# A change to a kernel

A Trainium2 kernel in Tile. Each change is traced through the code before it is run; then its result is given, and at the end why.

## The inputs

From the reference program:

~~~python
D_MODEL = 1024
BATCH = 1
SEQ = 256
DEPTH = 2
GRID_W = 64
CTX_LEN = 256
N_MIXERS = 2
N_HEADS = 16
N_KV_HEADS = 4
HEAD_DIM = D_MODEL // N_HEADS
GROUP = N_HEADS // N_KV_HEADS
Q_DIM = N_HEADS * HEAD_DIM
KV_DIM = N_KV_HEADS * HEAD_DIM
WINDOW = 128
BLOCK = 128
ROPE_THETA = 10000.0
ROPE_QUARTER = HEAD_DIM // 4
CONV_WIDTH = 3
D_FF = 2816
N_MOD = 9
RMS_EPS = 1e-6
NEG_INF = -1e30
HALF_STEP = 0.5
kernel_name = 'hybrid_shortconv_swa_macaron_dit'
_drawn_inputs = setup_inputs
def setup_inputs(seed: int = 0) -> dict:
    key = jax.random.key(seed)
    ks = jax.random.split(key, 16)
    n_conv = (DEPTH + 1) // N_MIXERS
    n_attn = DEPTH // N_MIXERS
    def w(k, shape, fan_in, gain=1.0):
        return gain * fan_in ** -0.5 * jax.random.normal(k, shape, jnp.float32)
    return {
        'x': jax.random.normal(ks[0], (BATCH, SEQ, D_MODEL), jnp.float32),
        'c': jax.random.normal(ks[1], (BATCH, D_MODEL), jnp.float32),
        'ctx': jax.random.normal(ks[2], (BATCH, CTX_LEN, D_MODEL), jnp.float32),
        'c_ctx': jax.random.normal(ks[3], (D_MODEL,), jnp.float32),
        'w_mod': w(ks[4], (DEPTH, D_MODEL, N_MOD * D_MODEL), D_MODEL, 0.5),
        'b_mod': 0.02 * jax.random.normal(ks[5], (DEPTH, N_MOD * D_MODEL), jnp.float32),
        'norm_g': 1.0 + 0.05 * jax.random.normal(ks[6], (DEPTH, 6, D_MODEL), jnp.float32),
        'ffn_w_gu': w(ks[7], (DEPTH, 2, D_MODEL, 2 * D_FF), D_MODEL),
        'ffn_w_down': w(ks[8], (DEPTH, 2, D_FF, D_MODEL), D_FF),
        'conv_w_in': w(ks[9], (n_conv, D_MODEL, 3 * D_MODEL), D_MODEL),
        'conv_w': w(ks[10], (n_conv, CONV_WIDTH, D_MODEL), CONV_WIDTH),
        'conv_w_out': w(ks[11], (n_conv, D_MODEL, D_MODEL), D_MODEL),
        'attn_w_qkv': w(ks[12], (n_attn, D_MODEL, Q_DIM + 2 * KV_DIM), D_MODEL),
        'attn_w_o': w(ks[13], (n_attn, Q_DIM, D_MODEL), Q_DIM),
        'attn_sink': 0.5 * jax.random.normal(ks[14], (n_attn, N_HEADS), jnp.float32),
    }
def setup_inputs(seed=0):
    import zlib
    import numpy as np
    out = dict(_drawn_inputs(seed))
    spreads = {}
    factors = {'attn_sink': 8.0}
    for name, (base, spread) in spreads.items():
        noise = np.random.default_rng([zlib.crc32(name.encode()), seed]).standard_normal(out[name].shape)
        drawn = base * np.exp(spread * noise) if base else spread * noise
        out[name] = __import__('jax').numpy.asarray(drawn.astype(out[name].dtype))
    for name, factor in factors.items():
        out[name] = (out[name] * factor).astype(out[name].dtype)
    return out
~~~

## The kernel

This version passes the check below.

~~~python
from contextlib import ExitStack
import numpy as np
import concourse.bass as bass
import concourse.bacc as bacc
import concourse.tile as tile
from concourse import mybir
from concourse.bass_utils import run_bass_kernel_spmd
from concourse.masks import make_identity
F32 = mybir.dt.float32
F32R = mybir.dt.float32r
BF16 = mybir.dt.bfloat16
AF = mybir.ActivationFunctionType
ALU = mybir.AluOpType
AX = mybir.AxisListType
P = 128
D = 1024
KT = D // P
S = 256
N = 2 * S
DFF = 2816
FT = DFF // P
CHUNKS = ((0, 8), (8, 15), (15, 22))
HQ, HKV, HD = 16, 4, 64
GRID_W = 64
EPS = 1e-6
SLOT = 8
RING = 8
RAW = 3
HEAD = 4
AT = (2.3, 3.6, 14.5, 15.7)
X = slice(0, S)
Z = slice(S, N)
ALL = slice(0, N)
MODS = [(0, 1, 1), (0, 0, 1), (0, 2, 1), (0, 4, 1), (0, 3, 1), (0, 5, 1), (0, 7, 1), (0, 6, 1), (0, 8, 1),
        (1, 1, 1), (1, 0, 1), (1, 2, 1), (1, 4, 1), (1, 3, 1), (1, 5, 0), (1, 7, 0), (1, 6, 0), (1, 8, 0)]
def q_perm():
    heads = []
    for t in range(8):
        p, j = divmod(t, 4)
        heads += [8 * p + j, 8 * p + 4 + j]
    return np.concatenate([np.arange(h * HD, (h + 1) * HD) for h in heads])
def tiles_of(w):
    k, m = w.shape
    return w.reshape(k // P, P, m // P, P).transpose(2, 0, 1, 3)
def slots_of(seq):
    n = seq.shape[0]
    return seq.reshape(n // SLOT, SLOT, P, P).transpose(0, 2, 1, 3).reshape(n // SLOT, P, SLOT * P)
def ffn_slots(w_gu, w_down):
    gu = tiles_of(w_gu)
    dn = tiles_of(w_down)
    out = []
    for a, b in CHUNKS:
        out.append(slots_of(np.stack([gu[a:b], gu[FT + a:FT + b]], 1).reshape(-1, P, P)))
        out.append(slots_of(dn[:, a:b].reshape(-1, P, P)))
    return out
def lay_out(i):
    f = np.float32
    w = []
    w += ffn_slots(i["ffn_w_gu"][0, 0], i["ffn_w_down"][0, 0])
    ci = tiles_of(i["conv_w_in"][0]).reshape(3, 8, KT, P, P)
    w.append(slots_of(ci[[1, 2, 0]].transpose(1, 0, 2, 3, 4).reshape(-1, P, P)))
    w.append(slots_of(tiles_of(i["conv_w_out"][0]).reshape(-1, P, P)))
    w += ffn_slots(i["ffn_w_gu"][0, 1], i["ffn_w_down"][0, 1])
    w += ffn_slots(i["ffn_w_gu"][1, 0], i["ffn_w_down"][1, 0])
    qkv = i["attn_w_qkv"][0]
    pm = q_perm()
    w.append(slots_of(tiles_of(np.concatenate([qkv[:, pm], qkv[:, D:D + 256]], 1)).reshape(-1, P, P)))
    v = qkv[:, D + 256:].reshape(2, 4, P, 256).transpose(0, 2, 1, 3).reshape(2, P, 1024)
    w.append(v)
    w.append(slots_of(tiles_of(i["attn_w_o"][0][pm]).reshape(-1, P, P)))
    w += ffn_slots(i["ffn_w_gu"][1, 1], i["ffn_w_down"][1, 1])
    wst = np.concatenate(w, 0)
    wm = i["w_mod"].reshape(2, D, 9, D).transpose(0, 2, 3, 1)
    wm = np.stack([wm[l, c] for l, c, _ in MODS]).reshape(len(MODS), KT, P, D)
    wm[0] = wm[0].reshape(D, D).T.reshape(KT, P, D)
    bm = i["b_mod"].reshape(2, 9, KT, P)
    bm = np.stack([bm[l, c] for l, c, _ in MODS]).transpose(2, 0, 1)
    ng = i["norm_g"].reshape(12, KT, P).transpose(2, 0, 1)
    cw = i["conv_w"][0].reshape(3, KT, P).transpose(2, 0, 1)
    xz = np.concatenate([i["x"][0], i["ctx"][0]], 0).reshape(N, KT, P).transpose(2, 1, 0)
    d = np.arange(HD)
    axis, half, quar = d // 32, (d // 16) % 2, d % 16
    tok = np.arange(S)
    inv = f(10000.0) ** (-(np.arange(16, dtype=f)) / f(16))
    pos = np.stack([(tok // GRID_W).astype(f), (tok % GRID_W).astype(f)])
    ang = pos[axis] * inv[quar][:, None]
    cos = np.tile(np.cos(ang), (2, 1)).astype(f)
    sin = np.tile(np.sin(ang), (2, 1)).astype(f)
    rot = np.zeros((P, P), f)
    for o in range(P):
        if half[o % HD] == 0:
            rot[o + 16, o] = -1.0
        else:
            rot[o - 16, o] = 1.0
    a = np.arange(P)
    m0 = np.where(a[None, :] <= a[:, None], 0.0, -1e30).astype(f)
    m1 = np.where(a[:, None] <= a[None, :], 0.0, -1e30).astype(f)
    cst = np.concatenate([cos, sin, cos * f(HD ** -0.5), sin * f(HD ** -0.5), rot, m0, m1], 1)
    cc = np.stack([i["c"].reshape(D), i["c_ctx"].reshape(D)])
    cp = cc.reshape(2, KT, P).transpose(2, 1, 0)
    vec = np.concatenate([cp.reshape(P, -1), bm.reshape(P, -1), ng.reshape(P, -1), cw.reshape(P, -1)], 1)
    arrays = dict(xz=xz, wst=wst, wmd=wm.reshape(-1, P, D), vec=vec, cst=cst, cc=cc.reshape(1, 2 * D),
                  snk=i["attn_sink"].reshape(1, HQ))
    return {k: np.ascontiguousarray(a) for k, a in arrays.items()}
class Kernel:
    def __init__(self, ctx, tc, a):
        self.tc, self.nc, self.a = tc, tc.nc, a
        nc = self.nc
        ent = ctx.enter_context
        self.cp = ent(tc.tile_pool(name="cp", bufs=1))
        self.ring = ent(tc.tile_pool(name="ring", bufs=RING))
        self.wk = ent(tc.tile_pool(name="wk", bufs=2))
        self.ps = ent(tc.tile_pool(name="ps", bufs=4, space=bass.MemoryType.PSUM))
        self.st = ent(tc.tile_pool(name="st", bufs=2, space=bass.MemoryType.PSUM))
        self.ut = ent(tc.tile_pool(name="ut", bufs=2, space=bass.MemoryType.PSUM))
        self.slot_at = 0
        self.slots = {}
        self.mod_at = 0
        self.mods = {}
        self.mod_due = None
        self.all_raw = 1 << 30
        cp = self.cp
        crow = []
        for v in range(2):
            t = self.ring.tile([1, D], F32, name="crow", tag="wmd", bufs=2)
            nc.sync.dma_start(out=t, in_=a["cc"][:, v * D:(v + 1) * D])
            crow.append(t)
        nvec = a["vec"].shape[1]
        self.vec = cp.tile([P, nvec], F32, name="vec")
        nc.sync.dma_start(out=self.vec, in_=a["vec"])
        n0 = 2 * KT
        nb = n0 + len(MODS) * KT
        self.bm = lambda m: self.vec[:, n0 + m * KT:n0 + (m + 1) * KT]
        self.g = lambda l, j: self.vec[:, nb + (6 * l + j) * KT:nb + (6 * l + j + 1) * KT]
        self.cw = lambda j, m: self.vec[:, nb + 96 + j * KT + m:nb + 96 + j * KT + m + 1]
        self.xra = cp.tile([P, KT, N], F32, name="xr")
        self.xr = [self.xra[:, k] for k in range(KT)]
        nc.sync.dma_start(out=self.xra[:, :, X], in_=a["xz"][:, :, X])
        self.ones = cp.tile([P, P], F32, name="ones")
        nc.gpsimd.memset(self.ones, 1.0)
        self.mean = cp.tile([P, 1], F32, name="mean")
        nc.gpsimd.memset(self.mean, 1.0 / D)
        self.mhalf = cp.tile([P, 2], F32, name="mhalf")
        nc.gpsimd.memset(self.mhalf, -0.5)
        self.ident = cp.tile([P, P], F32, name="ident")
        make_identity(nc, self.ident)
        self.sp = cp.tile([P, KT, 2], F32, name="sp")
        nc.scalar.activation(self.sp.rearrange("p k v -> p (k v)"), self.vec[:, 0:n0], AF.Silu)
        self.sc = [cp.tile([P, D], F32, name=f"sc{v}", tag=f"sc{v}") for v in range(2)]
        self.crow = crow
    def silu_rows(self, v):
        nc = self.nc
        for q in range(2):
            b = self.bank()
            nc.tensor.matmul(b, self.ones[0:1, :], self.crow[v][:, q * 512:(q + 1) * 512], start=True, stop=True)
            nc.scalar.activation(self.sc[v][:, q * 512:(q + 1) * 512], b, AF.Silu)
    def load(self):
        nc, s = self.nc, self.slot_at
        spare = s >= self.all_raw and s % 5 > 2
        self.slot_at += 1
        raw = self.ring.tile([P, SLOT * P], F32, name="raw", **(dict(tag="wmd", bufs=2) if spare else dict(tag="raw", bufs=RAW)))
        sub = nc.gpsimd if s < 4 else nc.vector
        nc.sync.dma_start(out=raw, in_=self.a["wst"][s])
        hi = self.ring.tile([P, SLOT * P], F32R, name="whi", tag="whi")
        lo = self.ring.tile([P, SLOT * P], F32R, name="wlo", tag="wlo")
        nc.scalar.activation(hi, raw, AF.Copy)
        sub.tensor_tensor(lo, raw, hi.bitcast(F32), ALU.subtract)
        return hi, lo
    def wtile(self, base, i):
        s, j = divmod(i, SLOT)
        s += base
        if s not in self.slots:
            assert s == self.slot_at, (s, self.slot_at)
            self.slots = {q: v for q, v in self.slots.items() if q > s - 12}
            self.slots[s] = self.load()
        hi, lo = self.slots[s]
        return hi[:, j * P:(j + 1) * P], lo[:, j * P:(j + 1) * P]
    def mod_fetch(self):
        m, j = divmod(self.mod_at, KT)
        self.mod_at += 1
        wt = self.ring.tile([P, D], F32, name="wmd", tag="wmd", bufs=2)
        self.nc.sync.dma_start(out=wt, in_=self.a["wmd"][m * KT + j])
        self.mod_due = (m, j, wt)
    def mod_step(self, last=False):
        nc = self.nc
        due = self.mod_due
        self.mod_due = None
        if not last:
            self.mod_fetch()
        if due is None:
            return
        m, j, wt = due
        l, c, both = MODS[m]
        if j == 0:
            self.mods[l, c] = [self.cp.tile([P, KT], F32, name=f"mod{l}_{c}_{v}") for v in range(1 + both)]
        for v in range(1 + both):
            self.dot(wt, v, self.bm(m)[:, j:j + 1], self.mods[l, c][v][:, j:j + 1])
        if j == KT - 1:
            for v in range(1 + both):
                t = self.mods[l, c][v]
                if c % 3 == 1:
                    nc.vector.scalar_tensor_tensor(t, t, 1.0, self.g(l, c // 3 * 2), ALU.add, ALU.mult)
                elif c % 3 == 2:
                    nc.vector.scalar_tensor_tensor(t, t, 1.0 if c == 5 else 0.5, self.g(l, c // 3 * 2 + 1),
                                                   ALU.mult, ALU.mult)
    def dot(self, wt, v, b, out):
        junk = self.wk.tile([P, D], BF16, name="junk", tag="junk", bufs=1)
        self.keep(self.nc.vector.tensor_tensor_reduce(junk, wt, self.sc[v], 1.0, b, ALU.mult, ALU.add, out))
    def keep(self, inst):
        self.tc.stamp_issue_order_token(inst.ins, "kept")
    def mods_until(self, n):
        while self.mod_at < n * KT:
            self.mod_step()
        if self.mod_due is not None:
            self.mod_step(True)
    def rms_of(self, parts):
        nc = self.nc
        prb = self.st.tile([P, 512], F32, name="prb", tag="st")
        pst = prb[:, S:S + 2]
        last = len(parts) - 1
        for t in range(2):
            for i, q in enumerate(parts):
                nc.tensor.matmul(pst[:, t:t + 1], q[:, t * P:(t + 1) * P], self.mean, start=i == 0, stop=i == last)
        ms = self.wk.tile([P, 2], F32, name="ms", tag="ms")
        nc.vector.tensor_scalar(ms, pst, EPS, None, ALU.add)
        r = self.wk.tile([P, 2], F32, name="rr", tag="rr")
        nc.gpsimd.tensor_tensor(r, ms, self.mhalf, ALU.pow)
        return prb, r
    def spread(self, prb, r):
        for t in range(2):
            self.nc.tensor.matmul(prb[:, t * P:(t + 1) * P], r[:, t:t + 1].to_broadcast([P, P]), self.ident,
                                  start=True, stop=True)
        return prb[:, :S]
    def half_bank(self):
        return self.ut.tile([P, 512], F32, name="ut", tag="ut")[:, :S]
    def new_h(self):
        self.h = [(self.cp.tile([P, N], F32R, name=f"hh{k}", tag=f"hh{k}"),
                   self.cp.tile([P, N], F32R, name=f"hl{k}", tag=f"hl{k}")) for k in range(KT)]
    def norms(self, v, y, parts, nxt, fold):
        nc = self.nc
        sl = (X, Z)[v]
        pr = self.rms_of(parts)
        yield
        r = self.spread(*pr)
        rb = r.rearrange("p (a s) -> p a s", a=1).to_broadcast([P, 2, S])
        for k in range(0, KT, 2):
            u = self.ut.tile([P, 512], F32, name="ut", tag="ut").rearrange("p (a s) -> p a s", a=2)
            xk = self.xra[:, k:k + 2, sl]
            nc.vector.tensor_mul(u, y[:, k:k + 2, sl], rb)
            nc.vector.tensor_add(xk, xk, u)
            if nxt is None:
                nc.sync.dma_start(out=self.a["out"][k:k + 2].rearrange("k p s -> p k s"), in_=xk)
                continue
            if k == 0:
                acc = sq = self.wk.tile([P, 2, S], F32, name="acc", tag="junk", bufs=1)
            else:
                sq = self.wk.tile([P, 2, S], F32, name="sq", tag="sq")
            nc.scalar.activation(sq, xk, AF.Square)
            if 0 < k < KT - 2:
                nc.gpsimd.tensor_tensor(acc, acc, sq, ALU.add)
        if nxt is None:
            return
        if fold:
            nc.vector.tensor_add(acc, acc, sq)
            nc.vector.tensor_add(acc[:, 0], acc[:, 0], acc[:, 1])
            parts = [acc[:, 0]]
        else:
            parts = [acc[:, 0], acc[:, 1], sq[:, 0], sq[:, 1]]
        yield
        pr = self.rms_of(parts)
        yield
        l, j = nxt
        a, sh = self.mods[l, 3 * j + 1][v], self.mods[l, 3 * j][v]
        r = self.spread(*pr)
        for k in range(KT):
            t = self.half_bank()
            hi, lo = self.h[k]
            nc.vector.scalar_tensor_tensor(t, self.xr[k][:, sl], a[:, k:k + 1], r, ALU.mult, ALU.mult)
            nc.scalar.activation(hi[:, sl], t, AF.Identity, bias=sh[:, k:k + 1])
            nc.vector.scalar_tensor_tensor(lo[:, sl], t, sh[:, k:k + 1], hi[:, sl].bitcast(F32), ALU.add,
                                           ALU.subtract)
    @staticmethod
    def weave(works, chain=None, at=()):
        at, t = list(at), 0.0
        for w in works:
            for us in w:
                t += us
                while at and t >= at[0]:
                    at.pop(0)
                    next(chain, None)
        for _ in chain or ():
            pass
    def groups(self, jobs, sl, rhs, base):
        nc = self.nc
        n = sl.stop - sl.start
        last = len(rhs) - 1
        for i, (rhi, rlo) in enumerate(rhs):
            for pt, w in jobs:
                whi, wlo = self.wtile(base, w + i)
                nc.tensor.matmul(pt[:, :n], whi, rhi[:, sl], start=i == 0, stop=False)
                nc.tensor.matmul(pt[:, :n], wlo, rhi[:, sl], start=False, stop=False)
                nc.tensor.matmul(pt[:, :n], whi, rlo[:, sl], start=False, stop=i == last)
            yield 3 * len(jobs) * n / 2350
    def bank(self):
        return self.ps.tile([P, 512], F32, name="mm", tag="mm")
    def hilo(self, pair, sl, src, sub=None, keep=False):
        hi, lo = pair
        self.nc.scalar.activation(hi[:, sl], src, AF.Copy)
        i = (sub or self.nc.vector).tensor_tensor(lo[:, sl], src, hi[:, sl].bitcast(F32), ALU.subtract)
        if keep:
            self.keep(i)
    def new_act(self, n):
        return [(self.cp.tile([P, N], F32R, name=f"ah{k}", tag=f"ah{k}"),
                 self.cp.tile([P, N], F32R, name=f"al{k}", tag=f"al{k}")) for k in range(n)]
    def new_y(self):
        return self.cp.tile([P, KT, N], F32, name="y", tag="y")
    def gate_up(self, sl, base, ms, act):
        nc = self.nc
        n = sl.stop - sl.start
        banks = [self.bank() for _ in range(2 * len(ms))]
        tiles = [(2 * m + q) * KT for m in ms for q in range(2)]
        if len(ms) == 1 and sl is ALL:
            for b, w in zip(banks, tiles):
                yield from self.groups([(b, w)], sl, self.h, base)
        else:
            for w in tiles:
                self.wtile(base, w)
            yield from self.groups(list(zip(banks, tiles)), sl, self.h, base)
        for i, m in enumerate(ms):
            pg, pu = banks[2 * i:2 * i + 2]
            sg = self.wk.tile([P, N], F32, name="sg", tag="tmp", bufs=3)
            nc.scalar.activation(sg[:, :n], pg[:, :n], AF.Silu)
            pr = self.wk.tile([P, N], F32, name="pr", tag="tmp", bufs=3)
            self.keep(nc.vector.tensor_mul(pr[:, :n], pu[:, :n], sg[:, :n]))
            self.hilo(act[m], sl, pr[:, :n], keep=True)
    def project(self, sl, base, m, nk, act, y, part, fin=None, fold=True):
        nc = self.nc
        n = sl.stop - sl.start
        p = self.bank()
        assert len(act) == nk
        yield from self.groups([(p, m * nk)], sl, act, base)
        ym = y[:, m, sl]
        if part in ("first", "only"):
            nc.scalar.activation(ym, p[:, :n], AF.Copy)
        else:
            self.keep(nc.vector.tensor_add(ym, ym, p[:, :n]))
        if part in ("last", "only"):
            parts, coef = fin
            if m == 0:
                parts.append(self.wk.tile([P, S], F32, name="accy", tag="accy0" if sl is X else "accy1", bufs=1))
                sq = parts[0]
            else:
                sq = self.wk.tile([P, S], F32, name="sqy", tag="sqy")
            nc.scalar.activation(sq, ym, AF.Square)
            if m == KT - 1 and not fold:
                parts.append(sq)
            elif m > 0:
                nc.gpsimd.tensor_tensor(parts[0], parts[0], sq, ALU.add)
            nc.scalar.activation(ym, ym, AF.Copy, scale=coef[:, m:m + 1])
    def tail(self, l, j, xz, base, nk, act, y, part, nxt):
        coef = self.mods[l, 3 * j + 2]
        parts = [[], []]
        if nxt is not None:
            self.new_h()
        works = [[self.project(sl, base, m, nk, act, y, part, (parts[v], coef[v]), xz) for m in range(KT)]
                 for v, sl in enumerate((X, Z)[:1 + xz])]
        self.weave(works[0])
        x = self.norms(0, y, parts[0], nxt, xz)
        if not xz:
            for _ in x:
                pass
            return None
        self.weave(works[1], x, AT)
        return self.norms(1, y, parts[1], nxt, True)
    def pacer(self, nmods, njobs):
        todo = nmods * KT - self.mod_at
        state = [0, 0]
        def pace(weight=1):
            state[0] += weight
            while state[1] < min(todo, -(-todo * state[0] // njobs)):
                self.mod_step()
                state[1] += 1
        return pace
    def ffn(self, l, j, xz, nxt, nmods, pending):
        first = l == 0 and j == 0
        base = 0 if first else self.slot_at
        y = self.new_y()
        full = ALL if xz else X
        pace = self.pacer(nmods, 2 * (22 - (2 if first else HEAD)) + 16)
        for ci, (a, b) in enumerate(CHUNKS):
            nk = b - a
            act = self.new_act(nk)
            m0 = 0
            if ci == 0:
                if first:
                    m0 = 2
                    self.weave([self.gate_up(ALL, base, range(m0), act)])
                elif xz:
                    m0 = HEAD
                    self.weave([self.gate_up(X, base, [m], act) for m in range(m0)], pending, AT)
                    self.weave([self.gate_up(Z, base, [m], act) for m in range(m0)])
            for m in range(m0, nk):
                self.weave([self.gate_up(full, base, [m], act)])
                pace(2)
            base += 2 * nk
            part = ("first", "mid", "last")[ci]
            if ci < 2:
                for m in range(KT):
                    self.weave([self.project(full, base, m, nk, act, y, part)])
                    pace()
            else:
                self.mods_until(nmods)
                rest = self.tail(l, j, xz, base, nk, act, y, part, nxt)
            base += nk
        return rest
    def conv(self, l, nxt, nmods, pending):
        nc = self.nc
        base = self.slot_at
        act = self.new_act(KT)
        y = self.new_y()
        pace = self.pacer(nmods, KT - 2)
        def mix(sl, m, cg, u, b):
            n = sl.stop - sl.start
            hs = slice(sl.start // S, sl.stop // S)
            nh = n // S
            cs = self.wk.tile([P, N], F32, name="sg", tag="tmp", bufs=3)
            nc.scalar.activation(cs[:, :n], cg[:, :n], AF.Copy)
            cu = self.wk.tile([P, 2, S + 2], F32, name="cu", tag="sq")
            nc.gpsimd.memset(cu[:, hs, 0:1], 0.0)
            nc.gpsimd.memset(cu[:, hs, S + 1:S + 2], 0.0)
            v3 = lambda t: t[:, :n].rearrange("p (h s) -> p h s", h=nh)
            nc.vector.tensor_mul(cu[:, hs, 1:S + 1], v3(u), v3(cs))
            t = self.wk.tile([P, N], F32, name="pr", tag="tmp", bufs=3)
            nc.scalar.activation(v3(t), cu[:, hs, 0:S], AF.Identity, scale=self.cw(0, m))
            nc.vector.scalar_tensor_tensor(v3(t), cu[:, hs, 1:S + 1], self.cw(1, m), v3(t), ALU.mult, ALU.add)
            nc.vector.scalar_tensor_tensor(v3(t), cu[:, hs, 2:S + 2], self.cw(2, m), v3(t), ALU.mult, ALU.add)
            nc.vector.tensor_mul(t[:, :n], b[:, :n], t[:, :n])
            self.hilo(act[m], sl, t[:, :n])
        def channel(sl, m):
            ps = [self.bank() for _ in range(3)]
            jobs = [(p, (3 * m + q) * KT) for q, p in enumerate(ps)]
            if sl is ALL:
                for q in jobs:
                    yield from self.groups([q], sl, self.h, base)
            else:
                for _, w in jobs:
                    self.wtile(base, w)
                yield from self.groups(jobs, sl, self.h, base)
            mix(sl, m, *ps)
        m0 = 2
        self.weave([channel(X, m) for m in range(m0)], pending, AT)
        self.weave([channel(Z, m) for m in range(m0)])
        for m in range(m0, KT):
            self.weave([channel(ALL, m)])
            pace()
        base += 3 * KT
        self.mods_until(nmods)
        return self.tail(l, 1, True, base, KT, act, y, "only", nxt)
    def attention(self, l, nxt, nmods, pending):
        nc, cp, wk = self.nc, self.cp, self.wk
        base = self.slot_at
        act = [(cp.tile([P, N], F32R, name=f"ah{k}", tag=f"ah{k}"),
                cp.tile([P, N], F32R, name=f"al{k}", tag=f"al{k}")) for k in range(KT)]
        rt = self.ring.tile([P, 4, S], F32, name="rtab", tag="raw", bufs=RAW)
        nc.sync.dma_start(out=rt, in_=self.a["cst"][:, :4 * S].rearrange("p (a s) -> p a s", a=4))
        rtab = [rt[:, 0:2], rt[:, 2:4]]
        msk = wk.tile([P, 3 * P], F32, name="msk", tag="junk", bufs=1)
        nc.scalar.dma_start(out=msk, in_=self.a["cst"][:, 4 * S:])
        rot = wk.tile([P, P], F32R, name="rot", tag="tmp", bufs=3)
        nc.scalar.activation(rot, msk[:, 0:P], AF.Copy)
        mib = wk.tile([P, 3 * P], BF16, name="mib", tag="tmp", bufs=3)
        mkb, idb = mib[:, :2 * P], mib[:, 2 * P:]
        nc.vector.tensor_copy(mkb, msk[:, P:])
        nc.vector.tensor_copy(idb, self.ident)
        snk = cp.tile([P, HQ], F32, name="snk")
        nc.scalar.dma_start(out=snk, in_=self.a["snk"].partition_broadcast(P))
        kt = []
        for i in range(2):
            t = cp.tile([P, 2, N], F32R, name="kt", tag=f"sc{i}")
            kt.append((t[:, 0], t[:, 1]))
        def rope(p, pair, tab):
            rh = wk.tile([P, S], F32R, name="rh", tag="sqy")
            rl = wk.tile([P, S], F32R, name="rl", tag="accy0", bufs=1)
            self.hilo((rh, rl), X, p[:, X])
            t1 = wk.tile([P, S], F32, name="t1", tag="sq")
            nc.scalar.activation(t1, p[:, X], AF.Copy)
            nc.gpsimd.tensor_tensor(t1, t1, tab[:, 0], ALU.mult)
            yield
            pr = self.bank()
            nc.tensor.matmul(pr[:, X], rot, rh, start=True, stop=False)
            nc.tensor.matmul(pr[:, X], rot, rl, start=False, stop=True)
            t2 = wk.tile([P, S], F32, name="t2", tag="sq")
            nc.vector.tensor_mul(t2, pr[:, X], tab[:, 1])
            nc.gpsimd.tensor_tensor(t1, t1, t2, ALU.add)
            self.hilo(pair, X, t1)
        self.all_raw = base
        turning = []
        def query(t):
            p = self.bank()
            for i, us in enumerate(self.groups([(p, t * KT)], X, self.h, base)):
                if i == 5 and turning:
                    next(turning.pop(), None)
                yield us
            turning.append(rope(p, act[t], rtab[1]))
            next(turning[0])
        def key(i):
            p = self.bank()
            for q, us in enumerate(self.groups([(p, (8 + i) * KT)], ALL, self.h, base)):
                if q == 3 and turning:
                    next(turning.pop(), None)
                yield us
            turning.append(rope(p, kt[i], rtab[0]))
            next(turning[0])
            self.hilo(kt[i], Z, p[:, Z])
        self.weave([query(t) for t in range(8)], pending, AT)
        self.weave([key(i) for i in range(2)])
        base += 10
        vt = cp.tile([P, 2, 4, HKV, P], F32R, name="vt", tag="y")
        vv = [[vt[:, i, t] for t in range(4)] for i in range(2)]
        nc.gpsimd.memset(vt.bitcast(F32), 0.0)
        vps = [self.bank() for _ in range(4)]
        for s in range(2):
            for t in range(4):
                if s == 0 and t == 1:
                    next(turning.pop(), None)
                for q in range(4):
                    k = 4 * s + q
                    if base + s not in self.slots:
                        self.slots[base + s] = self.load()
                    wh, wl = (w[:, q * S:(q + 1) * S] for w in self.slots[base + s])
                    hh, hl = (h[:, t * P:(t + 1) * P] for h in self.h[k])
                    nc.tensor.matmul(vps[t][:, X], hh, wh, start=k == 0, stop=False)
                    nc.tensor.matmul(vps[t][:, X], hl, wh, start=False, stop=False)
                    nc.tensor.matmul(vps[t][:, X], hh, wl, start=False, stop=k == KT - 1)
        base += 2
        for t in range(4):
            src = vps[t][:, X].rearrange("p (g e d) -> p g e d", e=2, d=HD)
            for e in range(2):
                dh = vv[0][t].rearrange("p (g e) c -> p g e c", e=2)[:, :, e, e * HD:(e + 1) * HD]
                dl = vv[1][t].rearrange("p (g e) c -> p g e c", e=2)[:, :, e, e * HD:(e + 1) * HD]
                nc.scalar.activation(dh, src[:, :, e], AF.Copy)
                nc.vector.tensor_tensor(dl, src[:, :, e], dh.bitcast(F32), ALU.subtract)
        units = [(p2, qb, e) for p2 in range(2) for qb in range(2) for e in range(2)]
        soft, turned, pos = {}, {}, {}
        def scores(i):
            p2, qb, e = units[i]
            g = 2 * p2 + e
            rows = slice(e * HD, (e + 1) * HD)
            m4, s4, n4, es, r4 = (wk.tile([P, 4], F32, name=n, tag=n) for n in ("m4", "s4", "n4", "es", "r4"))
            pe = []
            kh, kl = (w[rows, :] for w in kt[p2])
            for j in range(4):
                qh, ql = (w[rows, qb * P:(qb + 1) * P] for w in act[4 * p2 + j])
                sp = self.bank()
                nc.tensor.matmul(sp, qh, kh, start=True, stop=False)
                nc.tensor.matmul(sp, qh, kl, start=False, stop=False)
                nc.tensor.matmul(sp[:, (1 - qb) * P:(2 - qb) * P], idb, mkb[:, qb * P:(qb + 1) * P], start=False,
                                 stop=False)
                nc.tensor.matmul(sp, ql, kh, start=False, stop=True)
                h = 4 * g + j
                nc.vector.tensor_reduce(m4[:, j:j + 1], sp, AX.X, ALU.max)
                nc.vector.tensor_scalar(n4[:, j:j + 1], m4[:, j:j + 1], snk[:, h:h + 1], -1.0, ALU.max, ALU.mult)
                e_ = cp.tile([P, 512], F32, name="pe", tag=f"hh{(4 * i + j) % 8}")
                nc.scalar.activation(e_, sp, AF.Exp, bias=n4[:, j:j + 1], accum_out=s4[:, j:j + 1])
                pe.append(e_)
            nc.vector.tensor_add(es, snk[:, 4 * g:4 * g + 4], n4)
            nc.scalar.activation(es, es, AF.Exp)
            nc.vector.tensor_add(s4, s4, es)
            nc.vector.reciprocal(r4, s4)
            dg = cp.tile([P, 4, P], F32, name="dg4", tag=f"hl{6 + i % 2}")
            for j in range(4):
                nc.gpsimd.tensor_scalar(dg[:, j], self.ident, r4[:, j:j + 1], None, ALU.mult)
            soft[i] = pe, dg
        def turn(i):
            pe, dg = soft.pop(i)
            turned[i] = []
            for kc in range(4):
                tp = self.ut.tile([P, 512], F32, name="tp", tag="ut")
                for j in range(4):
                    nc.tensor.matmul(tp[:, j * P:(j + 1) * P], pe[j][:, kc * P:(kc + 1) * P], dg[:, j], start=True,
                                     stop=True)
                q = 2 * ((4 * i + kc) % 3)
                th = cp.tile([P, 512], F32R, name="th", tag=f"hl{q}")
                tl = cp.tile([P, 512], F32R, name="tl", tag=f"hl{q + 1}")
                self.hilo((th, tl), ALL, tp)
                turned[i].append((th, tl))
        def values(i):
            p2, qb, e = units[i]
            g = 2 * p2 + e
            if e == 0:
                pos[i // 2] = self.st.tile([P, 512], F32, name="po", tag="st")
            po = pos[i // 2]
            for kc, (th, tl) in enumerate(turned.pop(i)):
                nc.tensor.matmul(po, vv[0][kc][:, g], th, start=e == 0 and kc == 0, stop=False)
                nc.tensor.matmul(po, vv[1][kc][:, g], th, start=False, stop=False)
                nc.tensor.matmul(po, vv[0][kc][:, g], tl, start=False, stop=e == 1 and kc == 3)
            if e == 1:
                for j in range(4):
                    osl = slice(S + qb * P, S + (qb + 1) * P)
                    self.hilo(act[4 * p2 + j], osl, po[:, j * P:(j + 1) * P])
        scores(0)
        for i in range(len(units)):
            if i + 1 < len(units):
                scores(i + 1)
            if i > 0:
                values(i - 1)
            turn(i)
        values(len(units) - 1)
        self.mods_until(nmods)
        y = self.new_y()
        oact = [(hi[:, S:], lo[:, S:]) for hi, lo in act]
        self.tail(l, 1, False, base, KT, oact, y, "only", nxt)
    def start(self):
        nc = self.nc
        xn = self.new_y()
        b1 = self.cp.tile([P, KT, 1], F32, name="b1")
        nc.vector.tensor_scalar(b1[:, :, 0], self.bm(0), 1.0, None, ALU.add)
        sca = self.cp.tile([P, KT, 2], F32, name="sca")
        shi = self.cp.tile([P, KT, 2], F32, name="shi")
        for c, t in ((1, sca), (0, shi)):
            self.mods[0, c] = [t[:, :, v] for v in range(2)]
        self.new_h()
        def fetch(c, k, tag, bufs):
            wt = self.ring.tile([P, D], F32, name="wmd", tag=tag, bufs=bufs)
            nc.sync.dma_start(out=wt, in_=self.a["wmd"][c * KT + k])
            return wt
        scale = [fetch(0, k, "whi", RING) for k in range(KT)]
        shift = [fetch(1, 0, "wlo", RING)]
        nc.sync.dma_start(out=self.xra[:, :, Z], in_=self.a["xz"][:, :, Z])
        shift.append(fetch(1, 1, "wlo", RING))
        for i in range(2):
            shift.append(fetch(1, 2 + i, "wlo", RING))
            for q in range(2):
                self.wtile(0, (2 * i + q) * SLOT)
        for i in range(2):
            shift.append(fetch(1, 4 + i, "wmd", 2))
        for i in range(2):
            shift.append(fetch(1, 6 + i, "raw", RAW))
        def stats(v):
            h = (X, Z)[v]
            sq = [self.cp.tile([P, 2, S], F32, name="sq0", tag=f"a{'hl'[v]}{i}") for i in range(4)]
            for i in range(4):
                nc.scalar.activation(sq[i], self.xra[:, 2 * i:2 * i + 2, h], AF.Square)
            for i, q in ((0, 1), (2, 3), (0, 2)):
                nc.vector.tensor_add(sq[i], sq[i], sq[q])
            pr = self.rms_of([sq[0][:, 0], sq[0][:, 1]])
            yield
            r = self.spread(*pr)
            rb = r.rearrange("p (a s) -> p a s", a=1).to_broadcast([P, 2, S])
            for k in range(0, KT, 2):
                nc.vector.tensor_mul(xn[:, k:k + 2, h], self.xra[:, k:k + 2, h], rb)
            yield
        ps = [self.bank() for _ in range(2)]
        sx, sz = stats(0), stats(1)
        for k in range(KT):
            for q in range(2):
                nc.tensor.matmul(ps[q][0:2, :], self.sp[:, k], scale[k][:, q * 512:(q + 1) * 512], start=k == 0,
                                 stop=k == KT - 1)
            if k in (2, 4):
                next(sx)
            if k in (1, 3):
                self.silu_rows(k // 2)
        pt = self.st.tile([P, 512], F32, name="pt", tag="st")
        next(sz)
        for q in range(2):
            row = self.wk.tile([2, N], F32, name="row", tag="sq")
            nc.scalar.activation(row, ps[q][0:2, :], AF.Copy)
            for j in range(4):
                c = 8 * q + 2 * j
                nc.tensor.matmul(pt[:, c:c + 2], row[:, j * P:(j + 1) * P], self.ident[0:2, 0:2], start=True, stop=True)
        nc.vector.tensor_add(sca, pt[:, 0:16].rearrange("p (k v) -> p k v", v=2), b1.to_broadcast([P, KT, 2]))
        g = self.g(0, 0).rearrange("p (k o) -> p k o", o=1)
        nc.vector.tensor_mul(sca, sca, g.to_broadcast([P, KT, 2]))
        next(sz)
        for k in range(KT):
            for v in range(2):
                self.dot(shift[k], v, self.bm(1)[:, k:k + 1], shi[:, k, v:v + 1])
            t = self.wk.tile([P, N], F32, name="sq", tag="sq")
            for v, h in enumerate((X, Z)):
                nc.scalar.activation(t[:, h], xn[:, k, h], AF.Identity, scale=sca[:, k, v:v + 1],
                                     bias=shi[:, k, v:v + 1])
            self.hilo(self.h[k], ALL, t, nc.gpsimd)
        self.mod_at = 2 * KT
    def build(self):
        self.start()
        p = self.ffn(0, 0, True, (0, 1), 8, None)
        p = self.conv(0, (0, 2), 8, p)
        p = self.ffn(0, 2, True, (1, 0), 14, p)
        p = self.ffn(1, 0, True, (1, 1), 18, p)
        self.attention(1, (1, 2), 18, p)
        self.ffn(1, 2, False, None, 18, None)
        assert self.slot_at == self.a["wst"].shape[0], self.slot_at
        assert self.mod_at == len(MODS) * KT
def build(nc, shapes):
    a = {n: nc.dram_tensor("in_" + n, s, F32, kind="ExternalInput").ap() for n, s in shapes.items()}
    a["out"] = nc.dram_tensor("out_y", (KT, P, S), F32, kind="ExternalOutput").ap()
    with tile.TileContext(nc, schedule_with_timeline_sim=True) as tc, ExitStack() as ctx:
        ctx.enter_context(tc.manual_schedule(engines={mybir.EngineType.PE}))
        Kernel(ctx, tc, a).build()
def kernel(**inputs):
    arrays = lay_out({k: np.asarray(v) for k, v in inputs.items()})
    nc = bacc.Bacc("TRN2", target_bir_lowering=False, num_devices=1)
    build(nc, {n: v.shape for n, v in arrays.items()})
    r = run_bass_kernel_spmd(nc, [{"in_" + n: v for n, v in arrays.items()}], core_ids=[0])
    y = r.results[0]["out_y"]
    return np.ascontiguousarray(y.reshape(D, S).T).reshape(1, S, D)
~~~

## The check

Each version is built for the chip and then run in the instruction-level simulator with its race detector on. The run must end, and the outputs must be finite and agree with the reference within bounds. A version can fail by a data race, a semaphore race, a deadlock, NaN or inf, wrong values, a read of memory that it has not written, or a refusal by the build. The simulator fills memory that was never written with NaN and refuses most reads of bytes that still belong to an earlier tile. Tile gives a tile its slot at its first write; tiles of one tag take their slots in the order in which the code first writes them, while other ready work may be reordered; a deadlock over slots is found when the kernel is built.

## Change 1, to the kernel above

~~~diff
--- before.py
+++ after.py
@@ -64,9 +64,9 @@
     w += ffn_slots(i["ffn_w_gu"][1, 0], i["ffn_w_down"][1, 0])
     qkv = i["attn_w_qkv"][0]
     pm = q_perm()
-    w.append(slots_of(tiles_of(np.concatenate([qkv[:, pm], qkv[:, D:D + 256]], 1)).reshape(-1, P, P)))
+    q = slots_of(tiles_of(qkv[:, pm]).reshape(-1, P, P))
     v = qkv[:, D + 256:].reshape(2, 4, P, 256).transpose(0, 2, 1, 3).reshape(2, P, 1024)
-    w.append(v)
+    w += [q[:6], slots_of(tiles_of(qkv[:, D:D + 256]).reshape(-1, P, P)), v, q[6:]]
     w.append(slots_of(tiles_of(i["attn_w_o"][0][pm]).reshape(-1, P, P)))
     w += ffn_slots(i["ffn_w_gu"][1, 1], i["ffn_w_down"][1, 1])
     wst = np.concatenate(w, 0)
@@ -156,7 +156,7 @@
             nc.scalar.activation(self.sc[v][:, q * 512:(q + 1) * 512], b, AF.Silu)
     def load(self):
         nc, s = self.nc, self.slot_at
-        spare = s >= self.all_raw and s % 5 > 2
+        spare = s >= self.all_raw and s % 5 > 2 and not self.no_wmd[0] <= s < self.no_wmd[1]
         self.slot_at += 1
         raw = self.ring.tile([P, SLOT * P], F32, name="raw", **(dict(tag="wmd", bufs=2) if spare else dict(tag="raw", bufs=RAW)))
         sub = nc.gpsimd if s < 4 else nc.vector
@@ -478,51 +478,56 @@
         for i in range(2):
             t = cp.tile([P, 2, N], F32R, name="kt", tag=f"sc{i}")
             kt.append((t[:, 0], t[:, 1]))
-        def rope(p, pair, tab):
-            rh = wk.tile([P, S], F32R, name="rh", tag="sqy")
-            rl = wk.tile([P, S], F32R, name="rl", tag="accy0", bufs=1)
+        def rope(p, pair, tab, late=False):
+            rh, rl = (w[:, Z] for w in pair)
             self.hilo((rh, rl), X, p[:, X])
-            t1 = wk.tile([P, S], F32, name="t1", tag="sq")
+            t1 = wk.tile([P, S], F32, name="t1", tag="sqy" if late else "sq")
             nc.scalar.activation(t1, p[:, X], AF.Copy)
             nc.gpsimd.tensor_tensor(t1, t1, tab[:, 0], ALU.mult)
             yield
             pr = self.bank()
             nc.tensor.matmul(pr[:, X], rot, rh, start=True, stop=False)
             nc.tensor.matmul(pr[:, X], rot, rl, start=False, stop=True)
-            t2 = wk.tile([P, S], F32, name="t2", tag="sq")
+            t2 = wk.tile([P, S], F32, name="t2", tag="accy0", bufs=1)
             nc.vector.tensor_mul(t2, pr[:, X], tab[:, 1])
             nc.gpsimd.tensor_tensor(t1, t1, t2, ALU.add)
             self.hilo(pair, X, t1)
         self.all_raw = base
+        self.no_wmd = (base + 12, base + 20)
         turning = []
-        def query(t):
-            p = self.bank()
-            for i, us in enumerate(self.groups([(p, t * KT)], X, self.h, base)):
-                if i == 5 and turning:
-                    next(turning.pop(), None)
+        def project(ts, sl, first, done):
+            banks = [self.bank() for _ in ts]
+            for i in range(len(ts)):
+                self.wtile(base, (first + i) * KT)
+            for i, us in enumerate(self.groups([(b, (first + j) * KT) for j, b in enumerate(banks)], sl, self.h, base)):
+                if i in (3, 5, 7) and turning:
+                    next(turning.pop(0), None)
                 yield us
-            turning.append(rope(p, act[t], rtab[1]))
-            next(turning[0])
-        def key(i):
-            p = self.bank()
-            for q, us in enumerate(self.groups([(p, (8 + i) * KT)], ALL, self.h, base)):
-                if q == 3 and turning:
-                    next(turning.pop(), None)
-                yield us
-            turning.append(rope(p, kt[i], rtab[0]))
-            next(turning[0])
-            self.hilo(kt[i], Z, p[:, Z])
-        self.weave([query(t) for t in range(8)], pending, AT)
-        self.weave([key(i) for i in range(2)])
-        base += 10
-        vt = cp.tile([P, 2, 4, HKV, P], F32R, name="vt", tag="y")
+            for t, b in zip(ts, banks):
+                done(t, b)
+        def query(ts, first):
+            def done(t, b):
+                turning.append(rope(b, act[t], rtab[1], t in ts[1:]))
+                next(turning[-1])
+            return project(ts, X, first, done)
+        def keyx(ts, first):
+            def done(t, b):
+                turning.append(rope(b, kt[t], rtab[0]))
+                next(turning[-1])
+            return project(ts, X, first, done)
+        def keyz(ts, first):
+            return project(ts, Z, first, lambda t, b: self.hilo(kt[t], Z, b[:, :S]))
+        self.weave([query((0, 1, 2), 0), query((3,), 3), query((4,), 4), query((5,), 5), keyx((0,), 6), keyx((1,), 7)],
+                   pending, AT)
+        self.weave([keyz((0,), 6), keyz((1,), 7)])
+        while turning:
+            next(turning.pop(0), None)
+        base += 8
+        vt = cp.tile([P, 2, 4, S], F32R, name="vt", tag="y")
         vv = [[vt[:, i, t] for t in range(4)] for i in range(2)]
-        nc.gpsimd.memset(vt.bitcast(F32), 0.0)
         vps = [self.bank() for _ in range(4)]
         for s in range(2):
             for t in range(4):
-                if s == 0 and t == 1:
-                    next(turning.pop(), None)
                 for q in range(4):
                     k = 4 * s + q
                     if base + s not in self.slots:
@@ -534,78 +539,83 @@
                     nc.tensor.matmul(vps[t][:, X], hh, wl, start=False, stop=k == KT - 1)
         base += 2
         for t in range(4):
-            src = vps[t][:, X].rearrange("p (g e d) -> p g e d", e=2, d=HD)
-            for e in range(2):
-                dh = vv[0][t].rearrange("p (g e) c -> p g e c", e=2)[:, :, e, e * HD:(e + 1) * HD]
-                dl = vv[1][t].rearrange("p (g e) c -> p g e c", e=2)[:, :, e, e * HD:(e + 1) * HD]
-                nc.scalar.activation(dh, src[:, :, e], AF.Copy)
-                nc.vector.tensor_tensor(dl, src[:, :, e], dh.bitcast(F32), ALU.subtract)
-        units = [(p2, qb, e) for p2 in range(2) for qb in range(2) for e in range(2)]
-        soft, turned, pos = {}, {}, {}
+            self.hilo((vv[0][t], vv[1][t]), X, vps[t][:, X])
+        units = [(p2, qb, jp) for p2 in range(2) for jp in range(2) for qb in range(2)]
+        soft, turned = {}, {}
         def scores(i):
-            p2, qb, e = units[i]
-            g = 2 * p2 + e
-            rows = slice(e * HD, (e + 1) * HD)
+            p2, qb, jp = units[i]
             m4, s4, n4, es, r4 = (wk.tile([P, 4], F32, name=n, tag=n) for n in ("m4", "s4", "n4", "es", "r4"))
-            pe = []
-            kh, kl = (w[rows, :] for w in kt[p2])
-            for j in range(4):
-                qh, ql = (w[rows, qb * P:(qb + 1) * P] for w in act[4 * p2 + j])
-                sp = self.bank()
-                nc.tensor.matmul(sp, qh, kh, start=True, stop=False)
-                nc.tensor.matmul(sp, qh, kl, start=False, stop=False)
-                nc.tensor.matmul(sp[:, (1 - qb) * P:(2 - qb) * P], idb, mkb[:, qb * P:(qb + 1) * P], start=False,
-                                 stop=False)
-                nc.tensor.matmul(sp, ql, kh, start=False, stop=True)
-                h = 4 * g + j
-                nc.vector.tensor_reduce(m4[:, j:j + 1], sp, AX.X, ALU.max)
-                nc.vector.tensor_scalar(n4[:, j:j + 1], m4[:, j:j + 1], snk[:, h:h + 1], -1.0, ALU.max, ALU.mult)
-                e_ = cp.tile([P, 512], F32, name="pe", tag=f"hh{(4 * i + j) % 8}")
-                nc.scalar.activation(e_, sp, AF.Exp, bias=n4[:, j:j + 1], accum_out=s4[:, j:j + 1])
-                pe.append(e_)
-            nc.vector.tensor_add(es, snk[:, 4 * g:4 * g + 4], n4)
+            pe = [None] * 4
+            rows = [slice(e * HD, (e + 1) * HD) for e in range(2)]
+            qs = slice(qb * P, (qb + 1) * P)
+            for jj in range(2):
+                sp = [self.bank() for _ in range(2)]
+                for a, (x, w) in enumerate(((0, 0), (0, 1), (1, 0))):
+                    for e in range(2):
+                        nc.tensor.matmul(sp[e], act[4 * p2 + 2 * jp + jj][x][rows[e], qs], kt[p2][w][rows[e], :],
+                                         start=a == 0, stop=False)
+                for e in range(2):
+                    nc.tensor.matmul(sp[e][:, (1 - qb) * P:(2 - qb) * P], idb, mkb[:, qs], start=False, stop=True)
+                for e in range(2):
+                    c = 2 * e + jj
+                    h = 4 * (2 * p2 + e) + 2 * jp + jj
+                    nc.vector.tensor_reduce(m4[:, c:c + 1], sp[e], AX.X, ALU.max)
+                    nc.vector.tensor_scalar(n4[:, c:c + 1], m4[:, c:c + 1], snk[:, h:h + 1], -1.0, ALU.max, ALU.mult)
+                    pe[c] = cp.tile([P, 512], F32, name="pe", tag=f"hh{(4 * i + c) % 8}")
+                    nc.scalar.activation(pe[c], sp[e], AF.Exp, bias=n4[:, c:c + 1], accum_out=s4[:, c:c + 1])
+            sk = snk[:, 8 * p2:8 * p2 + 8].rearrange("p (e j) -> p e j", e=2)[:, :, 2 * jp:2 * jp + 2]
+            nc.vector.tensor_add(es.rearrange("p (e j) -> p e j", e=2), sk, n4.rearrange("p (e j) -> p e j", e=2))
             nc.scalar.activation(es, es, AF.Exp)
             nc.vector.tensor_add(s4, s4, es)
             nc.vector.reciprocal(r4, s4)
-            dg = cp.tile([P, 4, P], F32, name="dg4", tag=f"hl{6 + i % 2}")
-            for j in range(4):
-                nc.gpsimd.tensor_scalar(dg[:, j], self.ident, r4[:, j:j + 1], None, ALU.mult)
+            dg = self.ring.tile([P, 4, P], F32, name="dg4", tag="wmd", bufs=2)
+            for c in range(4):
+                nc.gpsimd.tensor_scalar(dg[:, c], self.ident, r4[:, c:c + 1], None, ALU.mult)
             soft[i] = pe, dg
-        def turn(i):
-            pe, dg = soft.pop(i)
             turned[i] = []
-            for kc in range(4):
-                tp = self.ut.tile([P, 512], F32, name="tp", tag="ut")
-                for j in range(4):
-                    nc.tensor.matmul(tp[:, j * P:(j + 1) * P], pe[j][:, kc * P:(kc + 1) * P], dg[:, j], start=True,
-                                     stop=True)
-                q = 2 * ((4 * i + kc) % 3)
-                th = cp.tile([P, 512], F32R, name="th", tag=f"hl{q}")
-                tl = cp.tile([P, 512], F32R, name="tl", tag=f"hl{q + 1}")
-                self.hilo((th, tl), ALL, tp)
-                turned[i].append((th, tl))
-        def values(i):
-            p2, qb, e = units[i]
-            g = 2 * p2 + e
-            if e == 0:
-                pos[i // 2] = self.st.tile([P, 512], F32, name="po", tag="st")
-            po = pos[i // 2]
-            for kc, (th, tl) in enumerate(turned.pop(i)):
-                nc.tensor.matmul(po, vv[0][kc][:, g], th, start=e == 0 and kc == 0, stop=False)
-                nc.tensor.matmul(po, vv[1][kc][:, g], th, start=False, stop=False)
-                nc.tensor.matmul(po, vv[0][kc][:, g], tl, start=False, stop=e == 1 and kc == 3)
-            if e == 1:
-                for j in range(4):
+        def turn(i, kc):
+            pe, dg = soft[i]
+            tp = self.ut.tile([P, 512], F32, name="tp", tag="ut")
+            for c in range(4):
+                nc.tensor.matmul(tp[:, c * P:(c + 1) * P], pe[c][:, kc * P:(kc + 1) * P], dg[:, c], start=True,
+                                 stop=True)
+            q = 2 * kc
+            th = cp.tile([P, 512], F32R, name="th", tag=f"hl{q}")
+            tl = cp.tile([P, 512], F32R, name="tl", tag=f"hl{q + 1}")
+            self.hilo((th, tl), ALL, tp)
+            turned[i].append((th, tl))
+        def values(i, kc):
+            p2, qb, jp = units[i]
+            if kc == 0:
+                po[i] = self.st.tile([P, 512], F32, name="po", tag="st")[:, :S]
+            for a, (x, w) in enumerate(((0, 0), (0, 1), (1, 0))):
+                for e in range(2):
+                    g = 2 * p2 + e
+                    nc.tensor.matmul(po[i][e * HD:(e + 1) * HD], vv[w][kc][:, g * HD:(g + 1) * HD],
+                                     turned[i][kc][x][:, e * S:(e + 1) * S], start=kc == 0 and a == 0,
+                                     stop=kc == 3 and a == 2)
+            if kc == 3:
+                for jj in range(2):
                     osl = slice(S + qb * P, S + (qb + 1) * P)
-                    self.hilo(act[4 * p2 + j], osl, po[:, j * P:(j + 1) * P])
+                    self.hilo(act[4 * p2 + 2 * jp + jj], osl, po[i][:, jj * P:(jj + 1) * P])
+        po = {}
         scores(0)
+        self.weave([query((6,), 0)])
         for i in range(len(units)):
             if i + 1 < len(units):
                 scores(i + 1)
-            if i > 0:
-                values(i - 1)
-            turn(i)
-        values(len(units) - 1)
+            if i == 0:
+                self.weave([query((7,), 1)])
+            for kc in range(4):
+                if i > 0:
+                    values(i - 1, kc)
+                turn(i, kc)
+            if i == 0:
+                while turning:
+                    next(turning.pop(0), None)
+        for kc in range(4):
+            values(len(units) - 1, kc)
+        base += 2
         self.mods_until(nmods)
         y = self.new_y()
         oact = [(hi[:, S:], lo[:, S:]) for hi, lo in act]
~~~

### Trace

1. The hunks, in order.
 - `lay_out`: the attention weight slots become q[:6], k, v, q[6:], which is 6+2+2+2 slots.
 - `load`: a `no_wmd` window is added to the choice of tag for `raw`.
 - `rope`: `rh`/`rl` move into the Z half of `pair`. `t1` may use tag `sqy`, and `t2` uses `accy0`.
 - Projections: `project`, `query`, `keyx` and `keyz` work on groups of banks. `turning` becomes a FIFO list. Queries 6 and 7 move later.
 - `vt` loses its padding and its memset and becomes [P,2,4,S].
 - `scores`: units are indexed (p2, jp, qb). Two banks are used at a time, `pe` takes tags `hh{(4i+c)%8}`, and `dg` moves to ring tag `wmd`.
 - `turn` and `values` go by kc. `th`/`tl` take tags `hl0..7`, and `po` is split by partition half.
 - Main loop: `scores(0)`, then `query((6,), 0)`, `scores(1)`, `query((7,), 1)`, then the kc loops.

2. Does the weight order match the reads? Each `ffn` takes 66 slots, so attention starts at 66+24+8+66+66 = 230. Queries 0..5 read slots 230..235. `keyx` with first = 6 and 7 reads 236 and 237, which are the k slots. `base += 8` gives 238, and v reads 238 and 239. `base += 2` gives 240, so query 6 reads slot 240 and query 7 reads 241; the closures see the rebound `base`. The last `base += 2` gives 242 for the o projection, as before. `wtile` asserts `s == self.slot_at`: after v, `slot_at` is 240, so it holds.

3. Is `no_wmd` read before it exists? The `and` stops at `s >= self.all_raw` until `self.all_raw = base`, and `no_wmd` is set on the line after that. The window is 242..249, which keeps raw tiles out of `wmd` while `dg` uses it. This closes.

4. Can `rh`/`rl` in the Z half be clobbered? For keys, `keyz` also writes `kt[t]` Z. `query((0,1,2))` leaves three ropes, and query 3 pops them at i = 3, 5, 7. After that one rope is popped per projection at i = 3. The rope of kt[0] finishes inside `keyx((1,))`. The rope of kt[1] finishes inside `keyz((0,))` at i = 3, before `keyz((1,))` writes kt[1] Z. For queries, act[t] Z is next written by the `values` output, and act[6] and act[7] finish their ropes by the end of iteration 0. The order of the code is right, and Tile tracks these accesses.

5. Is the unpadded `vt` legal? `hilo` writes all 256 columns of each t. `values` reads `vv[w][kc][:, g*64:(g+1)*64]`, giving M = 64 into `po[i][e*64:(e+1)*64]`. For e = 0 the output covers quadrants 0-1, and for e = 1 quadrants 2-3. The Trainium skill's PSUM page says that `first_mm` clears bits only in the quadrants written, so two open groups in one bank are independent here. The moving operand is `e*S:(e+1)*S` of th. `turn` stores c = 2e+jj at c*128, so e picks columns e*256 onward. Head h = 4(2*p2+e)+2*jp+jj corresponds to act tile 4*p2+2*jp+jj, half e. This is consistent with `q_perm`.

6. Are the scores sound? The K = 64 matmuls on rows 0-63 and 64-127 go to different banks `sp[0]` and `sp[1]`, so no two row tiles of these matmuls write one bank. The mask matmul follows with stop. `sk` is [P,2,2], matching `n4` viewed by (e, j). The values come out right if the instructions can run.

7. Who still owns `hh0..hh3` when `scores(0)` runs? `new_h` in the previous tail made `self.h[k]` in pool `cp` with tag `hh{k}` and bufs=1, and attention allocates no new h before its own tail. `scores(0)` writes `pe[c] = cp.tile(..., tag=f"hh{(4 * i + c) % 8}")`, which is hh0..hh3 in the same pool. After it, `query((6,), 0)` runs `self.groups(..., X, self.h, base)`, which reads `rhi` of all eight k, including hh0..hh3, and query 7 does so too. In the old code all queries, keys and values were traced before `scores(0)`. A tile's release depends on all its accessors, so the h[0] slot frees only after the matmuls of queries 6 and 7. The first write of pe[0], the Exp, waits for that.

8. Can those matmuls run without that Exp? They need a bank. Pool `ps` tag `mm` has 4 slots. `scores(0)` takes four tiles: two at jj=0 and two at jj=1. Each is read last by its Exp, `nc.scalar.activation(pe[c], sp[e], AF.Exp, ...)`. Query 6 calls `self.bank()` for a fifth tile. Tiles of one tag are first written in code order, so the fifth needs one of these four released. The release of any of them needs an Exp into hh0, hh1, hh2 or hh3:
 - c=0 (jj=0,e=0) writes hh0.
 - c=2 (jj=0,e=1) writes hh2.
 - c=1 (jj=1,e=0) writes hh1.
 - c=3 (jj=1,e=1) writes hh3.
 All four are held by `self.h`, whose remaining reader is query 6 itself.

9. Could reordering escape? PE is under `manual_schedule(engines={mybir.EngineType.PE})`, so its program order stands, and bank order puts query 6 fifth in any case. Without the bank limit, query 7 would still sit behind the four banks of `scores(1)`, whose predecessors need the same Exps. The cycle is: query 6 matmul → mm slot → Exp of `scores(0)` → hh slot → query 6 matmul. No timing choice breaks it.

10. Remaining places. `th`/`tl` in hl0..7 are first written in `turn(0, kc)`, after query 7's last read of hl, so that side would not cycle. `dg` has two `wmd` slots; `scores(i+1)` writes the second while unit i's is still read, and the third waits on unit i's turns, which stand earlier on PE. `rt` holds one of three `raw` slots until query 7's rope, leaving two for slots 240 and 241.

11. Weighing: layout, indexing, the PSUM groups and the rope scratch all hold. The cycle over the `hh` slots and the four `mm` banks is present on every schedule and comes before any value is computed. A slot deadlock is found at the build, so a deadlock is the expected first failure.

Verdict before the run: it deadlocks (chance of passing: 4 in 100).

### Result

The version deadlocked.

~~~text
DeadlockException: Deadlock detected!
Tile whi_13027 (needed by I-13029, InstActivation from kernel.py::166) is waiting for a slot of tag 'whi' (without tag= or offset=, a tile's tag is its name) of pool 'ring' (bufs=8); all of that tag's slots are held by whi_11837, whi_11923, whi_12812, whi_12847, whi_12883, whi_12919, whi_12955, whi_12991.
Tile pe_11801 (needed by I-11802, InstActivation from kernel.py::565) is waiting for a slot of tag 'hh0' of pool 'cp' (bufs=1); all of that tag's slots are held by hh0_10592.
Tile mm_11834 (needed by I-11841, InstMatmult from kernel.py::300) is waiting for a slot of tag 'mm' (without tag= or offset=, a tile's tag is its name) of pool 'ps' (bufs=4); all of that tag's slots are held by mm_11789, mm_11790, mm_11807, mm_11808.
Tile pe_11805 (needed by I-11806, InstActivation from kernel.py::565) is waiting for a slot of tag 'hh2' of pool 'cp' (bufs=1); all of that tag's slots are held by hh2_10596.
Tile raw_13194 (needed by I-13195, InstDMACopy from kernel.py::163) is waiting for a slot of tag 'raw' (without tag= or offset=, a tile's tag is its name) of pool 'ring' (bufs=3); all of that tag's slots are held by raw_13025, raw_13061, rtab_11170.
Tile pe_11819 (needed by I-11820, InstActivation from kernel.py::565) is waiting for a slot of tag 'hh1' of pool 'cp' (bufs=1); all of that tag's slots are held by hh1_10594.
Tile pe_11823 (needed by I-11824, InstActivation from kernel.py::565) is waiting for a slot of tag 'hh3' of pool 'cp' (bufs=1); all of that tag's slots are held by hh3_10598.
If the tiles on a line above must be live at the same time, raise bufs= for their tag or give some of them another tag.
  line 713, in kernel: build(nc, {n: v.shape for n, v in arrays.items()})
  line 707, in build: with tile.TileContext(nc, schedule_with_timeline_sim=True) as tc, ExitStack() as ctx:
~~~

## Trying a fix

Steps 7 and 8 found it: pe_11801, pe_11805, pe_11819 and pe_11823 wait for hh0 to hh3, and mm_11834 for the four banks. Units 0 and 1 precede query 7's last read of `self.h`, so both need other space; `whi` and `wlo` have free slots.

~~~diff
--- before.py
+++ after.py
@@ -562,5 +562,8 @@
                     nc.vector.tensor_reduce(m4[:, c:c + 1], sp[e], AX.X, ALU.max)
                     nc.vector.tensor_scalar(n4[:, c:c + 1], m4[:, c:c + 1], snk[:, h:h + 1], -1.0, ALU.max, ALU.mult)
-                    pe[c] = cp.tile([P, 512], F32, name="pe", tag=f"hh{(4 * i + c) % 8}")
+                    if i < 2:
+                        pe[c] = self.ring.tile([P, 512], F32, name="pe", tag=("whi", "wlo")[c % 2])
+                    else:
+                        pe[c] = cp.tile([P, 512], F32, name="pe", tag=f"hh{(4 * i + c) % 8}")
                     nc.scalar.activation(pe[c], sp[e], AF.Exp, bias=n4[:, c:c + 1], accum_out=s4[:, c:c + 1])
             sk = snk[:, 8 * p2:8 * p2 + 8].rearrange("p (e j) -> p e j", e=2)[:, :, 2 * jp:2 * jp + 2]
~~~

Units 0 and 1 hold four of eight slots in each ring tag, leaving four for the weights of queries 6 and 7. Unit 2 first touches hh0 after query 7, so the cycle opens. No tag grows, so the SBUF total stays. The remaining risk is what the deadlock hid: the mask matmul that closes its group but writes only half a bank, the two half-partition groups in `po`, and the new rope scratch. Their traced order and indices hold. Chance of passing: 82 in 100.

The patched version was refused by the build.

~~~text
DOES NOT COMPILE: (Matmult: I-12060)Source Kernel "kernel:"File "kernel.py",line 597 [INTERNAL_ERROR] [NCC_IXCG864] ISA check failed
 6# 0x000055D52C14559B in bin/walrus_driver
[cut]
~~~

### A second try, on top of the first

The first fault is gone: the build got past slot allocation, and a refusal that the deadlock hid now shows, on I-12060 at line 597, a Matmult that fails the ISA check; the trace text is cut. Counted from the activation at 565, three lines lower after the patch, 597 is the matmul in `values`. Its output `po[i][e * HD:(e + 1) * HD]` starts at partition 64 for e=1, with float32r operands. The Trainium skill's PSUM page says float32r matmuls force col_grp=0xf, all four column groups, which likely rules out that column tile. Step 5 missed this. A repair that keeps the float32r operands needs outputs from partition 0. The 128 columns of `vv` for p2 hold both heads, so one M=128 matmul over all 512 columns of th supplies them without padding, and evacuation picks the two useful blocks.

~~~diff
--- before.py
+++ after.py
@@ -591,15 +591,16 @@
             p2, qb, jp = units[i]
             if kc == 0:
-                po[i] = self.st.tile([P, 512], F32, name="po", tag="st")[:, :S]
+                po[i] = self.st.tile([P, 512], F32, name="po", tag="st")
             for a, (x, w) in enumerate(((0, 0), (0, 1), (1, 0))):
-                for e in range(2):
-                    g = 2 * p2 + e
-                    nc.tensor.matmul(po[i][e * HD:(e + 1) * HD], vv[w][kc][:, g * HD:(g + 1) * HD],
-                                     turned[i][kc][x][:, e * S:(e + 1) * S], start=kc == 0 and a == 0,
-                                     stop=kc == 3 and a == 2)
+                nc.tensor.matmul(po[i], vv[w][kc][:, p2 * P:(p2 + 1) * P], turned[i][kc][x],
+                                 start=kc == 0 and a == 0, stop=kc == 3 and a == 2)
             if kc == 3:
                 for jj in range(2):
                     osl = slice(S + qb * P, S + (qb + 1) * P)
-                    self.hilo(act[4 * p2 + 2 * jp + jj], osl, po[i][:, jj * P:(jj + 1) * P])
+                    for e in range(2):
+                        rows = slice(e * HD, (e + 1) * HD)
+                        c = 2 * e + jj
+                        self.hilo([w[rows, :] for w in act[4 * p2 + 2 * jp + jj]], osl,
+                                  po[i][rows, c * P:(c + 1) * P])
         po = {}
         scores(0)
~~~

Every float32r output now starts at partition 0 and spans 128 partitions and 512 columns, one full bank and one accumulation group. Head e sits in rows e*64 and columns e*256, and block c=2e+jj picks it, matching `turn`. The other blocks are finite and unread. The `st` tiles already had full size, so PSUM does not grow. The remaining risk is another hidden refusal, or the mask matmul that carries the stop but writes only part of its bank. Chance of passing: 86 in 100.

The patched version passed the check.

The run confirms that no slot cycle or build refusal remains and that the values agree; the patched version was not run on a chip. The patch cures both faults. It gives up four `whi` and four `wlo` slots to units 0 and 1 and the half-partition tiles in `values`, and doubles the evacuations. "Every float32r output now" spanning "512 columns" holds in the attention only for `values` and the full-bank score matmuls; its projections and ropes write 256. The first try's "`whi` and `wlo` have free slots" was not so for `whi` at the deadlock: the message shows all eight held, by weights loaded ahead. The patch works there because the code writes the `pe` tiles of unit 0 before the weights of query 6 and those of unit 1 before the weights of query 7.

## Why change 1 failed

A slot frees only after all readers of its tile, by the code and the message, and the banks of a tag are handed out in code order. Before the change every reader of `self.h` was traced ahead of `scores(0)`, so no projection's bank had to wait for an Exp that waited for that projection.

The second fault has its own rule. The Trainium skill's PSUM page says that a float32r matmul forces the full column-group mask. The build refused the form that wrote 64 partitions per head, the second head from partition 64, and passed the one that writes 128 from partition 0. That fits the rule, though the text of the refusal names neither the field nor the head whose matmul it is. Before the change the zero padding of `vt` made every `values` matmul 128 columns wide with its output at partition 0. The change dropped the padding and that protection with it.

On a chip the second fault would not arise either, since the refused version yields no program.

On a chip. The build stops while the instructions are being ordered, so no program exists and nothing reaches a chip.

The trace in hindsight. Steps 7 and 8 decided it. Step 9 is false in one sentence: query 7 would sit behind `scores(1)`, "whose predecessors need the same Exps". Without a bank limit the score matmuls wait for no Exp. The Exps of `scores(1)` write hh4 to hh7, since (4*1+c)%8 is 4..7; `self.h` holds those too, but neither query's matmuls would wait for any of these Exps, so the two queries could run and free `self.h`. The bank limit is part of the cycle. Step 8 calls query 6 the remaining reader of `self.h`; query 7 reads it too, as step 7 says, so the hh slots would not free after query 6 alone. Step 10's count of `raw` agrees with the message. Step 5 found the unpadded `vt` legal and step 11 said that the PSUM groups hold; the first try's run refutes this for the 64-partition outputs of `values`. The rule about zero regions in step 5 is not at fault: it tells which groups may be open together, not which column tiles a float32r matmul may use. The unpadded layout itself stands in the patched version, which passed. Both forecasts doubted the mask matmul; it writes 128 of its bank's 512 columns, a quarter and not the half that the first try names, and the passing run met no objection to it.

To carry over. When a projection is moved behind a step that reuses its input's single-slot tags, list every later reader of the old tiles. Then count whether the accumulator banks suffice for those readers to run before the new tiles' first writes. When a matmul's output is split by partition, check that its dtype permits that column tile as well as whether the groups may share a bank.
